# A change to a kernel

A Trainium2 kernel in raw Bass. Each change is traced through the code before it is run; then its result is given, and at the end why.

## The inputs

From the reference program:

~~~python
D_MODEL = 1024
BATCH = 1
SEQ = 256
DEPTH = 2
HEAD_DIM = 64
N_HEADS = D_MODEL // HEAD_DIM
N_KV_HEADS = 4
GROUP = N_HEADS // N_KV_HEADS
ROPE_THETA = 10000.0
RMS_EPS = 1e-6
NEG_INF = -1e30
POS_INF = 1e30
IDX_HEADS = 8
IDX_DIM = HEAD_DIM
DSA_TOPK = 256
DSA_Q_BLOCK = 128
CMP_LEN = 32
CMP_STRIDE = 16
CMP_HIDDEN = 256
SLC_LEN = 64
SLC_TOPN = 16
WINDOW = 512
NSA_Q_BLOCK = 64
N_NSA_BRANCH = 3
D_FF = 256 * ((8 * D_MODEL // 3 + 255) // 256)
N_EXPERTS = 8
TOP_K_EXPERTS = 2
D_FF_EXPERT = 7 * D_MODEL // 2
N_A_LAYERS = max(1, DEPTH // 2)
N_B_LAYERS = DEPTH - N_A_LAYERS
N_DENSE_LAYERS = (DEPTH + 1) // 2
N_MOE_LAYERS = DEPTH // 2
A_WIDTHS = (N_HEADS * HEAD_DIM, N_KV_HEADS * HEAD_DIM, N_KV_HEADS * HEAD_DIM, IDX_HEADS * IDX_DIM, IDX_DIM, IDX_HEADS)
A_IN = sum(A_WIDTHS)
B_IN = N_HEADS * HEAD_DIM + N_NSA_BRANCH * N_HEADS
KV_WIDTH = 2 * N_NSA_BRANCH * N_KV_HEADS * HEAD_DIM
F32 = jnp.float32
DEPTH_2 = 1
GRID_W = 64
CTX_LEN = 256
D_MIX = D_MODEL
def setup_inputs(seed=0):
    out = dict(first_inputs(seed))
    for name, value in second_inputs(seed + 1).items():
        if name != "x":
            out[name + "_2"] = value
    return out
def setup_inputs(seed=0):
    import zlib
    import numpy as np
    out = dict(_drawn_inputs(seed))
    spreads = {}
    factors = {'kv_gain': 3.488,
     'b_kv_ada': 8.0,
     'g_post_ffn_2': 4.748,
     'conv_b_2': 8.0,
     'mlstm_skip_2': 3.585,
     'b_router_group_2': 2.72,
     'b_router_expert_2': 8.0}
    for name, (base, spread) in spreads.items():
        noise = np.random.default_rng([zlib.crc32(name.encode()), seed]).standard_normal(out[name].shape)
        drawn = base * np.exp(spread * noise) if base else spread * noise
        out[name] = jnp.asarray(drawn.astype(out[name].dtype))
    for name, factor in factors.items():
        out[name] = (out[name] * factor).astype(out[name].dtype)
    return out
~~~

## The kernel

This version passes the check below. Parts that the changes do not touch are left out, as marked.

~~~python
import math
from contextlib import ExitStack
import numpy as np
import concourse.bass as bass
from concourse import mybir
F32 = mybir.dt.float32
I32 = mybir.dt.int32
ACT = mybir.ActivationFunctionType
ALU = mybir.AluOpType
AX = mybir.AxisListType.X
P = 128
D = 1024
KT = D // P
T = 256
# ... lines 15 to 27 left out
MH = 4
# ... lines 29 to 36 left out
RR = (1, 2, 3, 4, 5)
TABLE = 32
assert E2 + 2 * T // 64 < TABLE
PACK = [
# ... lines 41 to 47 left out
    ("router", KT * E1), ("router2", KT * 20), ("brouter2", 20), ("pe_k", 16), ("pe_v", 16),
# ... lines 49 to 60 left out
def program(nc, A, out):
    with ExitStack() as ctx:
# ... lines 63 to 75 left out
        uT = sb("uT", [P, KT, T])
# ... lines 77 to 88 left out
        psum = ctx.enter_context(nc.psum_tensor("psum", [P, 8, 512], F32))
# ... lines 90 to 95 left out
        def ar(o, n):
            return arena[:, o:o + n]
# ... lines 98 to 113 left out
        oT = ar(8192, 2048).rearrange("p (a n) -> p a n", a=8)
        cmp_src = [ar(11296, 1280).rearrange("p (g n) -> p g n", g=5), ar(8192, 1280).rearrange("p (g n) -> p g n", g=5)]
        hid60 = ar(10240, 240).rearrange("p (v c n) -> p v c n", v=2, c=2)
        kcT = ar(10480, 60).rearrange("p (g n) -> p g n", g=4)
        vc = ar(10540, 256).rearrange("p (g n) -> p g n", g=4)
        grow, wrow = ar(7168, 512), ar(7680, 512)
        rows_by_slot = ar(9728, D)
        sg = ar(8192, 1024).rearrange("p (i a n) -> p i a n", i=2, a=2)
        hid = ar(9216, 1024).rearrange("p (i a n) -> p i a n", i=2, a=2)
        zs = ar(0, 1024).rearrange("p (a n) -> p a n", a=4)
        sincos = uk
        q2 = ar(1024, 2048).rearrange("p (a n) -> p a n", a=4)
# ... lines 126 to 132 stand in the diff
        state0 = ar(8208, 8 * 129).rearrange("p (j n) -> p j n", j=8)
        kw = ar(9240, 512).rearrange("p (i t n) -> p i t n", i=2, t=2)
        qc = ar(9752, 258).rearrange("p (i n) -> p i n", i=2)
        uf = ar(10272, 1024).rearrange("p (a n) -> p a n", a=4)
        pack2 = ar(11296, NPACK2)
        v2 = sq.rearrange("p a n -> p (a n)").rearrange("p (a n) -> p a n", a=4)
        score = sb("score", [P, 3, T])
        prob = sb("prob", [P, 3, T])
        probT = sb("probT", [P, 2, 2, P])
        nmx = sb("nmx", [P, 3, 4])
        rsum = sb("rsum", [P, 4, 4])
# ... lines 144 to 189 left out
        res = sem("results")
        act_took = sem("act_took"); dve_took = sem("dve_took")
# ... lines 192 to 194 left out
        s_hT = sem("h_ready")
        s_ang = sem("angles_ready"); s_trig = sem("trig_ready")
        s_sq = sem("squares_ready"); s_shift = sem("blocks_shifted"); s_norm = sem("normed"); s_part = sem("blocks_scaled")
        s_sqc = sem("context_squares"); s_normc = sem("context_normed")
# ... lines 199 to 206 left out
        s_hid = sem("hidden_ready"); s_dn = sem("down_done"); s_y = sem("y_taken")
# ... lines 208 to 211 left out
        s_ctxT = sem("context_ready"); s_pad = sem("pads_zero"); s_blk = sem("blocks_ready")
# ... lines 213 to 223 left out
        def add(name, src, a, b, rel=None, slot=None):
# ... lines 225 to 239 left out
        for n, (c0, c1) in enumerate(((0, 512), (512, 1024), (1024, 1536), (1536, 2048), (2048, 2120))):
# ... lines 241 to 266 left out
        for n, (c0, c1) in enumerate(((0, 512), (512, 1024), (1024, 1072))):
# ... lines 268 to 277 left out
        for n in range(2):
            add_cols(f"win2.{n}", A["w_in_2"][0], 512 * n, 512 * n + 512)
# ... lines 280 to 282 left out
        add_cols("win2.2", A["w_in_2"][0], 1024, 1536)
# ... lines 284 to 288 left out
        for n, nm in enumerate([f"ada0.{c}" for c in range(12)] + [f"{n}.{c}" for n, _, c in ada_rest]):
            freed[nm] = (s_acc, n + 1)
        jobs = []
        taken = {"A": 0, "V": 0}
        took_sem = {"A": act_took, "V": dve_took}
        seen = {"A": 0, "V": 0}
        mark = {}
        def open_job(pe, label, who):
            n = len(jobs)
            if n >= len(RR):
                _, w, k = jobs[n - len(RR)]
                pe.wait_ge(took_sem[w], k)
            taken[who] += 1
            jobs.append((label, who, taken[who]))
            mark.setdefault(label, []).append((took_sem[who], taken[who]))
            return psum[:, RR[n % len(RR)], :], mark[label][-1]
        def next_job(eng, label, who):
            n = [i for i, j in enumerate(jobs) if j[1] == who][seen[who]]
            assert jobs[n][0] == label, (jobs[n], label)
            seen[who] += 1
            eng.wait_ge(res, n + 1)
            return psum[:, RR[n % len(RR)], :]
        def b3(ap, a):
            return ap.rearrange("p (a n) -> p a n", a=a)
        def bc(ap, a):
            return ap.rearrange("p (a n) -> p a n", a=1).to_broadcast([ap.shape[0], a, ap.shape[1]])
# ... lines 315 to 329 left out
        def srange(j, t):
            return (0, P * (t + 1)) if j < MH else (P * t, T)
# ... lines 332 to 335 left out
        def M2(i, which):
            return mods[:, 112:208].rearrange("p (a w) -> p a w", w=2)[:, KT * i:KT * i + KT, which]
        ctx_sq = ar(6160, 2048).rearrange("p (k n) -> p k n", k=KT)
        root_c, rstd_c = trig[:, 0, :], trig[:, 1, :]
# ... lines 340 to 345 left out
        def _(pe):
            def chunk(name):
                slot, val, a, b = place[name]
                pe.wait_ge(land[slot], val)
                return ring[:, slot, 0:a * b].rearrange("p (a b) -> p a b", a=a)
            def column_sums(n, acc, base):
                pe.wait_ge(s_acc, n)
                for j in range(4):
                    for r in range(0, P, 32):
                        mm = pe.matmul(psum[r:r + 32, 0, base + j:base + j + 1], acc[:, P * j + r:P * j + r + 32],
                                       ones[:, 0:1], start=True, stop=True, skip_group_check=True)
                mm.then_inc(s_sums, 1)
            def ada2_step(s):
# ... lines 359 to 361 left out
                for k in ((0,), (1,), (2, 3), (4, 5), (6, 7), ())[i]:
                    if k == 0:
                        ada2_step.w = [chunk(f"ada2.{3 * p + x}") for x in range(3)]
# ... lines 365 to 372 left out
            def ada2_columns():
                pe.wait_ge(s_rowc, 12)
                for x in range(3):
                    b, _ = open_job(pe, "acol", "V")
# ... lines 377 to 381 left out
                    mm.then_inc(res, 1)
            def norm():
                b, _ = open_job(pe, "ms", "A")
# ... lines 385 to 389 left out
                mm.then_inc(res, 1)
            norm.n = 0
            def shifted(base, k):
                if base is not None:
                    pe.wait_ge(s_shift, base + k + 1)
            def proj(label, who, wt, c0, nblk, X, rows=P, last=False, kt=KT, base=None):
                b, took = open_job(pe, label, who)
                for j in range(nblk):
                    for k in range(kt):
                        if j == 0:
                            shifted(base, k)
                        mm = pe.matmul(b[0:rows, T * j:T * j + T], wt[:, k, c0 + P * j:c0 + P * j + rows],
                                       X[:, k, :], start=(k == 0), stop=(k == kt - 1))
                mm.then_inc(res, 1)
                return took
            def tokproj(label, who, wt, c0, w, X):
# ... lines 406 to 410 left out
                mm.then_inc(res, 1)
# ... lines 412 to 414 left out
            def transposes_in(rows, signal, val):
                pe.wait_ge(signal, val)
                for t in range(NT):
                    for g in range(2):
# ... lines 419 to 422 left out
                        mm.then_inc(res, 1)
            def rope_unit(kind, r):
                pe.wait_ge(*mark["raw"][r])
                src = raw[:, r % 2]
                if kind == "pair":
                    b, _ = open_job(pe, "rot", "V")
                    pe.matmul(b, pk("rot"), src, start=True, stop=True).then_inc(res, 1)
                elif kind in ("dup", "vdup"):
                    for j in range(2):
                        for m in (("dup", "rotdup") if kind == "dup" else ("dup",)):
# ... lines 433 to 435 left out
                            mm.then_inc(res, 1)
                else:
                    for m in ("dup0", "rotdup0"):
                        b, _ = open_job(pe, m, "V")
                        pe.matmul(b[:, 0:T], pk(m)[0:HD, :], src[0:HD, 0, :], start=True, stop=True).then_inc(res, 1)
            def attention(kind, ks, vs, extra=None):
                units, base = att_units(kind), att_base[kind]
# ... lines 443 to 450 left out
                def turns(u):
                    g, t, br, L = units[u]
                    nk, w = -(-L // P), min(P, L)
                    pe.wait_ge(s_exp, base + u + 1)
# ... lines 455 to 460 left out
                def products(u):
                    g, t, br, L = units[u]
                    nk, w = -(-L // P), min(P, L)
                    pe.wait_ge(s_turned, base + u + 1)
                    if base + u:
                        pe.wait_ge(s_pvread, base + u)
# ... lines 467 to 487 left out
                for s in range(n + 2):
                    if s + 1 < n:
                        if s:
                            pe.wait_ge(s_scored, base + s)
# ... lines 492 to 542 left out
            def settle():
                pe.wait_ge(act_took, taken["A"])
                pe.wait_ge(dve_took, taken["V"])
# ... lines 546 to 549 left out
            def router(X, w, E, base):
                b, _ = open_job(pe, "router", "V")
                wr = pk(w, KT)
                for t in range(NT):
                    for k in range(KT):
                        if t == 0:
                            shifted(base, k)
                        mm = pe.matmul(b[:, E * t:E * t + E], X[:, k, P * t:P * t + P], wr[:, k, :],
                                       start=(k == 0), stop=(k == KT - 1))
                mm.then_inc(res, 1)
            def routing(m, X):
                M = mix[m]
                for t in range(NT):
                    for g in range(2):
# ... lines 564 to 566 left out
                        mm.then_inc(res, 1)
# ... lines 568 to 574 left out
                pe.matmul(b[:, 2 * E:3 * E], ones[:], a[:, 1, :], start=False, stop=True).then_inc(res, 1)
                pe.wait_ge(s_lg, m + 1)
                for o in (54, 46):
# ... lines 578 to 581 left out
                    mm.then_inc(res, 1)
# ... lines 583 to 591 left out
            def first_mixture():
# ... lines 593 to 606 left out
                pe.wait_ge(*mark["byt"][-1])
# ... lines 608 to 658 left out
            def second_mixture():
# ... lines 660 to 674 left out
                pe.wait_ge(*mark["byt"][-1])
# ... lines 676 to 725 left out
            w = chunk("win.0")
            proj("raw", "A", w, 0, 2, uT, base=0)
            proj("raw", "A", w, 256, 2, uT)
            frees("win.0")
            rope_unit("pair", 0)
            w = chunk("win.1")
            proj("raw", "A", w, 0, 2, uT)
            rope_unit("pair", 1)
            proj("raw", "A", w, 256, 2, uT)
            frees("win.1")
            rope_unit("pair", 2)
            w = chunk("win.2")
            proj("raw", "A", w, 0, 2, uT)
# ... lines 739 to 742 left out
            w = chunk("win.3")
            proj("raw", "A", w, 0, 2, uT)
            rope_unit("pair", 5)
            proj("raw", "A", w, 256, 2, uT)
            frees("win.3")
            rope_unit("pair", 6)
            w = chunk("win.4")
            proj("raw", "A", w, 0, 1, uT, rows=HD)
# ... lines 751 to 756 left out
            for t in range(NT):
                L = P * (t + 1)
                for h in range(IDX_H):
                    b, _ = open_job(pe, "I", "A")
                    r = (h % 2) * HD
                    pe.matmul(b[:, 0:L], iqT[r:r + HD, h // 2, P * t:P * t + P], ikd[r:r + HD, 0:L],
                              start=True, stop=True).then_inc(res, 1)
            pe.wait_ge(*mark["v"][0])
# ... lines 765 to 767 left out
            for n in range(2):
                w = chunk(f"wout.{n}")
                for i in range(2):
                    proj("mix", "V", w, 256 * i, 2, oT)
# ... lines 772 to 785 left out
            pe.wait_ge(s_y, 1)
            norm()
            w = chunk("wkv.0")
            proj("raw", "A", w, 0, 2, uk, base=16)
            proj("raw", "A", w, 256, 2, uk)
            frees("wkv.0")
            rope_unit("dup", 8)
            w = chunk("wkv.1")
            proj("raw", "A", w, 0, 2, uk)
# ... lines 795 to 798 left out
            w = chunk("wkv.2")
            proj("raw", "A", w, 0, 2, uk)
# ... lines 801 to 803 left out
            for n, nm in enumerate(("w1k", "w1v")):
                w = chunk(nm)
                b, _ = open_job(pe, "w1", "A")
# ... lines 807 to 813 left out
                mm.then_inc(res, 1)
                frees(nm)
            w2k, w2v = pk("w2k", 2), pk("w2v", 2)
            pe.wait_ge(*mark["w1"][1])
            b, _ = open_job(pe, "kc", "V")
            for cb in range(2):
                mm = pe.matmul(b[:, 0:60], w2k[:, cb, :], hid60[:, 0, cb, :], start=(cb == 0), stop=(cb == 1))
            mm.then_inc(res, 1)
            b, _ = open_job(pe, "vc", "V")
# ... lines 823 to 826 left out
            mm.then_inc(res, 1)
            w = chunk("wq.0")
            pe.wait_ge(s_norm, 3)
            proj("raw", "A", w, 0, 2, uT)
            proj("raw", "A", w, 256, 2, uT)
            frees("wq.0")
            rope_unit("pair", 12)
            w = chunk("wq.1")
            proj("raw", "A", w, 0, 2, uT)
            rope_unit("pair", 13)
            proj("raw", "A", w, 256, 2, uT)
            frees("wq.1")
            rope_unit("pair", 14)
            w = chunk("wq.2")
# ... lines 841 to 844 left out
            pe.wait_ge(*mark["vc"][0])
            pe.wait_ge(*mark["v"][2])
# ... lines 847 to 850 left out
                       lambda w, j, g: vt[0:w, 1, j, HD * g:HD * g + HD]], ada2_step)
            pe.wait_ge(s_otook, 8)
            for n in range(2):
                w = chunk(f"bout.{n}")
                for i in range(2):
                    proj("mix", "V", w, 256 * i, 2, oT)
                frees(f"bout.{n}")
            norm()
            ada2_columns()
            router(uT, "router", E1, 32)
            routing(0, uT)
# ... lines 862 to 868 stand in the diff
                    b, _ = open_job(pe, "xT", "V")
                    for k in range(4):
                        mm = pe.transpose(b[:, P * k:P * k + P], w[:, t, P * (4 * g + k):P * (4 * g + k) + P], ident)
                    mm.then_inc(res, 1)
# ... lines 873 to 901 stand in the diff
                    for sgm in range(2):
                        mm = pe.matmul(b[:, T * sgm:T * sgm + T], bd[:, P * j:P * j + P], xm[:, j, sgm, 1:1 + T],
                                       start=True, stop=True)
                    mm.then_inc(res, 1)
            for tt_ in range(4):
                b, _ = open_job(pe, "vtok", "A")
                for j in range(MH):
                    o = 1 + P * (tt_ % 2)
                    mm = pe.matmul(b[:, P * j:P * j + P], xm[:, j, tt_ // 2, o:o + P], bdv[:, P * j:P * j + P],
                                   start=True, stop=True)
                mm.then_inc(res, 1)
            pe.wait_ge(s_act2, 4)
            for label, bd in (("q2", bdq), ("k2", bdk)):
                for j in range(MH):
                    b, _ = open_job(pe, label, "A")
                    pe.matmul(b, bd[:, P * j:P * j + P], act2[:, j, :], start=True, stop=True).then_inc(res, 1)
            for tt_ in range(2):
                b, _ = open_job(pe, "ktok", "A")
                for j in range(MH):
                    mm = pe.matmul(b[:, P * j:P * j + P], act2[:, j, T + P * tt_:T + P * tt_ + P], bdk[:, P * j:P * j + P],
                                   start=True, stop=True)
                mm.then_inc(res, 1)
            wif = pk("wif").rearrange("p (b i n) -> p b i n", b=12, i=2)
            b, _ = open_job(pe, "gate8", "V")
            for n, X in enumerate((v2, q2, k2)):
                pe.wait_ge(*mark[("v2", "q2", "k2")[n]][3])
                for j in range(MH):
                    for i in range(2):
                        mm = pe.matmul(b[32 * i:32 * i + 8, :], wif[:, 4 * ((n + 2) % 3) + j, i, :], X[:, j, :],
                                       start=(n == 0 and j == 0), stop=(n == 2 and j == 3), skip_group_check=True)
            mm.then_inc(res, 1)
            w = chunk("win2.2")
            proj("uf", "A", w, 0, 2, uT)
            proj("uf", "A", w, 256, 2, uT)
            frees("win2.2")
            pe.wait_ge(s_decay, 1)
            pe.wait_ge(s_lat, 1)
            b, _ = open_job(pe, "gcols", "V")
# ... lines 940 to 943 left out
            pe.matmul(b[:, 32:40], cols[0:8, 60:61].to_broadcast([8, P]), ident[0:8, 0:8], start=True,
                      stop=True).then_inc(res, 1)
            pe.wait_ge(s_p2, 16)
            dc = pk2("dftc")
            for i in range(2):
                b, _ = open_job(pe, "cw", "A")
                mm = pe.matmul(b, dc[:, P * i:P * i + P], pk2("wfour"), start=True, stop=True)
                mm.then_inc(res, 1)
            def gate_scores(b, j, t):
                s0, s1 = srange(j, t)
                m = pk("causal", NT) if j < MH else pk2("anticausal", NT)
                pe.matmul(b[:, 0:s1 - s0], ident[0:8, j:j + 1].to_broadcast([8, P]), rstd[0:8, s0:s1], start=True, stop=False)
                return pe.matmul(b[:, 0:s1 - s0], ident, m[:, t, s0:s1], start=False, stop=True)
            for j in range(8):
                b, _ = open_job(pe, "c0", "A")
# ... lines 959 to 961 left out
                mm.then_inc(res, 1)
            pe.wait_ge(*mark["c0"][7])
            units = mlstm_units()
            for s in range(len(units) + 3):
                if s < len(units):
                    j, t = units[s]
                    s0, s1 = srange(j, t)
                    b, _ = open_job(pe, "r2", "A")
                    gate_scores(b, j, t).then_inc(res, 1)
                    b, _ = open_job(pe, "qk", "V")
                    pe.matmul(b[:, 0:s1 - s0], q2[:, j % 4, P * t:P * t + P], k2[:, j % 4, s0:s1], start=True,
                              stop=True).then_inc(res, 1)
                if 2 <= s < len(units) + 2:
# ... lines 975 to 977 left out
                    b, _ = open_job(pe, "sT", "A")
# ... lines 979 to 981 left out
                    mm.then_inc(res, 1)
                if s >= 3:
# ... lines 984 to 986 left out
                    b, _ = open_job(pe, "num", "V")
                    pe.wait_ge(*mark["sT"][u])
# ... lines 989 to 992 left out
                    pe.matmul(b[:, 256:385], q2[:, j % 4, P * t:P * t + P], state0[:, j, :], start=True,
                              stop=True).then_inc(res, 1)
            pe.wait_ge(*mark["uf"][1])
            pe.wait_ge(*mark["cw"][1])
            for t in range(NT):
                for i in range(2):
                    b, _ = open_job(pe, "ab", "A")
# ... lines 1000 to 1002 left out
                    mm.then_inc(res, 1)
            pe.wait_ge(*mark["ab"][3])
            dt_ = (pk2("dftt", 2), pk2("dfts", 2))
            for gp in range(2):
                b, _ = open_job(pe, "fT", "A")
# ... lines 1008 to 1013 left out
                mm.then_inc(res, 1)
            pe.wait_ge(s_hn, 1)
            for hp in range(2):
                b, _ = open_job(pe, "hT", "V")
# ... lines 1018 to 1020 left out
                mm.then_inc(res, 1)
            pe.wait_ge(s_m, 1)
            pe.wait_ge(*mark["fT"][1])
            for n in range(2):
                w = chunk(f"out2.{n}")
                for i in range(2):
                    b, _ = open_job(pe, "y", "A")
                    for jj in range(2):
                        for k in range(KT):
                            X = sq[:, k, :] if k < 4 else uf[:, k - 4, :]
                            mm = pe.matmul(b[:, T * jj:T * jj + T], w[:, k, 256 * i + P * jj:256 * i + P * jj + P], X,
                                           start=(k == 0), stop=(k == KT - 1))
                    mm.then_inc(res, 1)
# ... lines 1034 to 1040 stand in the diff
            second_mixture()
            pe.wait_ge(s_y, 6)
            norm()
            pe.wait_ge(s_hT, 32)
            for t in range(NT):
                for g in range(2):
                    b, _ = open_job(pe, "oT", "V")
                    for k in range(4):
                        mm = pe.transpose(b[:, P * k:P * k + P], hT[:, 4 * g + k, P * t:P * t + P], ident)
                    mm.then_inc(res, 1)
        @block.scalar
        def _(act):
            def copy_job(label, dst, view):
                b = next_job(act, label, "A")
                act.activation(dst, view(b), ACT.Copy).then_inc(act_took, 1)
            def norm(X, ready):
# ... lines 1057 to 1059 left out
                for i in range(4):
                    act.wait_ge(*ready(i))
                    act.activation(sq[:, 2 * i:2 * i + 2, :], X[:, 2 * i:2 * i + 2, :], ACT.Square).then_inc(s_sq, 1)
                b = next_job(act, "ms", "A")
                act.activation(root[:], b[:, 0:T], ACT.Sqrt, bias=epsc[:, 0:1]).then_inc(act_took, 1)
            norm.n = 0
            def h_pairs(v):
                return lambda i: (s_hT, 4 * v - 3 + i)
            def shift(dst, s, signal=None):
                for k in range(KT):
                    shift.n += 1
                    act.wait_ge(s_part, shift.n)
                    act.activation(dst[:, k, :], dst[:, k, :], ACT.Identity, bias=s[:, k:k + 1]).then_inc(s_shift, 1)
                if signal is not None:
                    act.wait_ge(s_shift, shift.n)
                    act.sem_inc(signal, 1)
            shift.n = 0
            def raws(r, rows=P, n=2):
                if r >= 2:
                    act.wait_ge(s_rope, r - 1)
                copy_job("raw", raw[0:rows, r % 2, 0:n, :], lambda b: b3(b, 2)[0:rows, 0:n, :])
            def attention(kind):
                units, base, heads = att_units(kind), att_base[kind], {"dsa": 0, "nsa": 4}[kind]
                n = len(units)
                def exponentials(u):
                    L = units[u][3]
                    x = expo[u % 3].rearrange("p (j n) -> p j n", j=4)
                    act.wait_ge(s_scored, base + u + 1)
# ... lines 1088 to 1092 left out
                def turned_copy(u):
                    L = units[u][3]
                    nk, w = -(-L // P), min(P, L)
                    act.wait_ge(s_turn, base + u + 1)
# ... lines 1097 to 1102 left out
                def heads_copy(g):
                    act.wait_ge(s_oT, heads + g + 1)
                    act.activation(oT[:, 2 * g:2 * g + 2, :], b3(psum[:, 1 + g, :], 2), ACT.Copy).then_inc(s_otook, 1)
# ... lines 1106 to 1115 left out
            def silu(half, n):
                for h in range(n):
# ... lines 1118 to 1120 left out
                    act.activation(sg[:, h % 2], b3(psum[:, h % 2, :], 2), ACT.Silu).then_inc(s_sg, 1)
# ... lines 1122 to 1124 left out
            def routing(m):
                for t in range(NT):
                    for g in range(2):
                        if m == 0:
                            copy_job("byt", by_token[:, t, 512 * g:512 * g + 512], lambda b: b)
                        else:
                            spread = by_token[:, t, :].rearrange("p (k n) -> p n k", k=KT)[:, HD * g:HD * g + HD, :]
                            copy_job("byt", spread, lambda b: b.rearrange("p (n k) -> p n k", k=KT))
                for dst in (grow, wrow):
                    copy_job("gr", dst, lambda b: b)
# ... lines 1135 to 1157 left out
            def second_mixture():
                M = mix[1]
                act.sem_inc(M.yA, 1)
# ... lines 1161 to 1172 left out
            act.dma_start(posi[:], A["positions"][0:1, :].to_broadcast([P, T])).then_inc(s_pos, 16)
# ... lines 1174 to 1177 left out
            shift(uT, M(0), s_norm)
# ... lines 1179 to 1182 left out
            copy_job("v", vt[:, 0], lambda b: b3(b, 2))
# ... lines 1184 to 1186 left out
            for t in range(NT):
                L = P * (t + 1)
                for h in range(IDX_H):
                    b = next_job(act, "I", "A")
# ... lines 1191 to 1196 left out
            shift(uT, M(3), s_norm)
            silu(0, HALVES0)
            norm(hT, h_pairs(3))
            shift(uk, M(12))
            shift(uT, M(6), s_norm)
# ... lines 1202 to 1204 left out
            copy_job("v", vt[:, 0], lambda b: b3(b, 2))
            raws(11)
            copy_job("v", vt[:, 1], lambda b: b3(b, 2))
            for n in range(2):
                b = next_job(act, "w1", "A")
# ... lines 1210 to 1215 left out
                ins.then_inc(act_took, 1)
            for r in range(12, 16):
                raws(r)
            b = next_job(act, "gates", "A")
            act.activation(gates[:], b[:, 0:96].rearrange("p (t n) -> p t n", t=2), ACT.Sigmoid).then_inc(act_took, 1)
            attention("nsa")
            norm(hT, h_pairs(4))
            shift(uT, M(9), s_norm)
            act.dma_start(sincos[:], A["sincos"][:, :, :]).then_inc(s_sc, 16)
            act.dma_start(pack2, A["pack2"][:, :]).then_inc(s_p2, 16)
            top(1)
# ... lines 1227 to 1243 stand in the diff
                if i == 0:
                    for j in range(MH):
                        act.wait_ge(s_conv, j + 1)
                        act.activation(act2[:, j, :], act2[:, j, :], ACT.Silu).then_inc(s_act2, 1)
            for j in range(MH):
                copy_job("v2", v2[:, j, :], lambda b: b)
            for i in range(4):
                copy_job("vtok", vtok[:, i, :, 0:P], lambda b: b3(b, 4))
            for dst, label in ((q2, "q2"), (k2, "k2")):
                for j in range(MH):
                    copy_job(label, dst[:, j, :], lambda b: b)
            for i in range(2):
                copy_job("ktok", ktok[:, i], lambda b: b3(b, 4))
# ... lines 1257 to 1260 left out
            copy_job("uf", uf[:, 0:2, :], lambda b: b3(b, 2))
            act.wait_ge(s_rows, 1)
            act.activation(t1r[0:8, 1, :], t1r[0:8, 1, :], ACT.Exp, bias=cols[0:8, 61:62]).then_inc(s_decay, 1)
            copy_job("uf", uf[:, 2:4, :], lambda b: b3(b, 2))
            for i in range(2):
                copy_job("cw", cw[:, i], lambda b: b3(b, 4))
            for j in range(8):
                copy_job("c0", state0[:, j, :], lambda b: b[:, 0:129])
# ... lines 1269 to 1271 left out
            for s in range(len(units) + 2):
                if s < len(units):
                    j, t = units[s]
                    s0, s1 = srange(j, t)
                    b = next_job(act, "r2", "A")
# ... lines 1277 to 1280 left out
                if s >= 2:
# ... lines 1282 to 1285 left out
                    if u >= 2:
                        act.wait_ge(*mark["num"][u - 2])
                    b = next_job(act, "sT", "A")
                    act.activation(probT[:, u % 2, 0:n, :], b3(b, 4)[:, 0:n, :], ACT.Copy).then_inc(act_took, 1)
            for t in range(NT):
                for i in range(2):
                    copy_job("ab", abv[:, t, i], lambda b: b3(b, 4))
            act.wait_ge(s_var, 1)
            act.activation(cols[:, 0:8], cols[:, 0:8], ACT.Sqrt, bias=epsc[:, 0:1]).then_inc(s_std, 1)
            for i in range(2):
                copy_job("fT", uf[:, 2 * i:2 * i + 2, :], lambda b: b3(b, 2))
            for i in range(4):
                copy_job("y", yT[:, 2 * i:2 * i + 2, :], lambda b: b3(b, 2))
            norm(yT, lambda i: mark["y"][i])
            norm(hT, h_pairs(7))
            shift(uT, M2(3, 0), s_norm)
# ... lines 1302 to 1308 left out
            norm(yT, lambda i: (s_y, 3 + i))
        @block.vector
        def _(dve):
            count = {}
            def V(ins, s=None):
                s = s or vec
                count[s] = count.get(s, 0) + 1
                ins.then_inc(s, 1)
                dve.wait_ge(s, count[s])
# ... lines 1318 to 1321 left out
            def scaled(dst, X, g, r):
                for k in range(KT):
                    stt(dst[:, k, :], X[:, k, :], g[:, k:k + 1], r, ALU.mult, ALU.mult).then_inc(s_part, 1)
            def norm(n, X, outs):
                dve.wait_ge(*mark["ms"][n])
                V(dve.reciprocal(rstd[:], root[:]))
                for dst, g in outs:
                    scaled(dst, X, g, rstd[:])
                count[s_norm] = count.get(s_norm, 0) + 1
            def mods_from(n, chunks, src0, w, bias, rep):
# ... lines 1332 to 1334 left out
                V(stt(m, o, float(D), bias.rearrange("p (a b) -> p a b", b=1).to_broadcast([P, w // rep, rep]), ALU.mult, ALU.add), s_mod)
# ... lines 1336 to 1344 left out
            def G(i):
                return gsc[:, KT * i:KT * i + KT]
            def rope_pair(dst, src, src_ready, n=2):
                b = next_job(dve, "rot", "V")
                dve.wait_ge(*src_ready)
                V(tt(b3(tmp[:, 0], 2), b3(b, 2), bc(trig[:, 1, :], 2), ALU.mult), dve_took)
                V(tt(b3(tmp[:, 1], 2), src, bc(trig[:, 0, :], 2), ALU.mult))
                return tt(dst, b3(tmp[:, 0], 2), b3(tmp[:, 1], 2), ALU.add)
            def rope_dup(dst, names=("dup", "rotdup"), n=2):
                b = next_job(dve, names[0], "V")
                w = n * T
                V(tt(b3(tmp[:, 1, 0:w], n), b3(b[:, 0:w], n), bc(trig[:, 0, :], n), ALU.mult), dve_took)
                b = next_job(dve, names[1], "V")
                V(tt(b3(tmp[:, 0, 0:w], n), b3(b[:, 0:w], n), bc(trig[:, 1, :], n), ALU.mult), dve_took)
                return tt(dst, b3(tmp[:, 0, 0:w], n), b3(tmp[:, 1, 0:w], n), ALU.add)
            def residual(gate, before=None):
                for i in range(4):
                    if before:
                        before(i)
                    b = next_job(dve, "mix", "V")
                    V(stt(hT[:, 2 * i, :], b[:, 0:T], gate[:, 2 * i:2 * i + 1], hT[:, 2 * i, :], ALU.mult, ALU.add))
                    V(stt(hT[:, 2 * i + 1, :], b[:, T:2 * T], gate[:, 2 * i + 1:2 * i + 2], hT[:, 2 * i + 1, :],
                          ALU.mult, ALU.add), dve_took)
                    dve.sem_inc(s_hT, 1)
            def ada2_columns():
                for x in range(3):
                    b = next_job(dve, "acol", "V")
# ... lines 1372 to 1375 left out
                    V(ins, dve_took)
            def attention(kind, masks, gate=None):
                units, base = att_units(kind), att_base[kind]
                nbr = 3 if gate is not None else 1
                def scored(u):
                    g, t, br, L = units[u]
                    dve.wait_ge(s_qk, base + u + 1)
# ... lines 1383 to 1385 left out
                def combine(u):
                    g, t, br, L = units[u]
                    dve.wait_ge(s_pv, base + u + 1)
# ... lines 1389 to 1396 left out
                    rb = r.rearrange("p (h o) -> p h o", o=1).to_broadcast([P, 4, HD])
# ... lines 1398 to 1406 left out
                    if nbr == 1:
                        dve.sem_inc(s_o, 1)
# ... lines 1409 to 1413 left out
            def ffn_static(half, n):
                for h in range(n):
# ... lines 1416 to 1419 left out
                    N(tt(hid[:, h % 2], sg[:, h % 2], b3(psum[:, 2 + h % 2, :], 2), ALU.mult), s_hid)
# ... lines 1421 to 1441 left out
            def first_mixture():
# ... lines 1443 to 1446 left out
                dve.sem_inc(M.s, 1)
# ... lines 1448 to 1478 left out
            def second_mixture():
# ... lines 1480 to 1486 left out
                dve.sem_inc(M.selg, 1)
                dve.sem_inc(M.yV, 1)
# ... lines 1489 to 1512 left out
            def add_sums(gate):
                for j in range(KT):
                    ins = stt(hT[:, j, :], psum[:, 4 + j // 2, T * (j % 2):T * (j % 2) + T], gate[:, j:j + 1], hT[:, j, :],
                              ALU.mult, ALU.add)
                    if j % 2:
                        V(ins)
                        dve.sem_inc(s_hT, 1)
                dve.sem_inc(s_y, 1)
            def first_max(oh, lg, shape, m, w):
                V(dve.tensor_reduce(m, lg, AX, ALU.max))
                V(tt(oh, lg, m.to_broadcast(shape), ALU.is_equal))
                V(tt(w, oh, pk("rank", 1)[:, :, 0:shape[-1]].to_broadcast(shape), ALU.mult))
                V(dve.tensor_reduce(cols3(40), w, AX, ALU.max))
                V(tt(oh, w, cols3(40).to_broadcast(shape), ALU.is_equal))
            def cols3(o):
                return cols[:, o:o + NT].rearrange("p (t a) -> p t a", a=1)
            def top2(m, lg, factor=None):
                M = mix[m]
                E, N = M.E, M.N
# ... lines 1532 to 1547 left out
                b = next_job(dve, "rank", "V")
                rkc = small[:, 7:10, 16:16 + E]
                V(ts(rkc, b[:, 0:3 * E].rearrange("p (a n) -> p a n", a=3), float(D), None, ALU.mult), dve_took)
                cnt, tiles, incl, base = rkc[:, 2, :], small[:, 4, 0:E], small[:, 4, 16:16 + E], small[:, 4, 32:32 + E]
# ... lines 1552 to 1557 left out
                V(tt(base, incl, tiles, ALU.subtract))
                V(ts(base, base, float(N), None, ALU.mult))
                V(tt(rkc[:, 0:2, :], rkc[:, 0:2, :], bc(base, NT), ALU.add))
                for i, oh in enumerate((oh1, oh2)):
# ... lines 1562 to 1578 left out
            def rope_staggered(n, g):
                b = next_job(dve, "dup", "V")
                V(tt(b3(tmp[:, 1], 2), b3(b, 2), bc(trig[:, 0, :], 2), ALU.mult), dve_took)
                b = next_job(dve, "rotdup", "V")
                V(tt(b3(tmp[:, 0], 2), b3(b, 2), bc(trig[:, 1, :], 2), ALU.mult), dve_took)
                return staggered(n, g, lambda dst, p, c: tt(dst, b3(tmp[:, 0], 2)[p, :, c], b3(tmp[:, 1], 2)[p, :, c], ALU.add))
# ... lines 1585 to 1588 left out
            for t in range(NT):
                for g in range(2):
                    b = next_job(dve, "xT", "V")
                    V(dve.tensor_copy(hT[:, 4 * g:4 * g + 4, P * t:P * t + P], b3(b, 4)), dve_took)
            dve.sem_inc(s_hT, 4)
# ... lines 1594 to 1597 left out
            gain(G(0), M(1), pk("attn_gain")[:, 0:KT])
            norm(0, hT, [(uT, G(0))])
# ... lines 1600 to 1606 left out
            for i, (turn, lift) in enumerate(((0.25, math.pi / 2), (0.0, 0.0))):
# ... lines 1608 to 1615 left out
            dve.sem_inc(s_ang, 1)
            dve.wait_ge(s_trig, 1)
            for i in range(4):
                V(rope_pair(qT[:, 2 * i:2 * i + 2, :], raw[:, i % 2], mark["raw"][i]), s_rope)
# ... lines 1620 to 1624 left out
            V(rope_pair(iqT[:, 0:2, :], raw[:, 1], mark["raw"][5]), s_rope)
            V(rope_pair(iqT[:, 2:4, :], raw[:, 0], mark["raw"][6]), s_rope)
            b = next_job(dve, "iw", "V")
            V(ts(iw[:], b[:, 0:16].rearrange("p (t n) -> p t n", t=2), IDX_H ** -0.5 * HD ** -0.5, None, ALU.mult), dve_took)
            V(rope_dup(b3(ikd, 1), ("dup0", "rotdup0"), 1), s_rope)
            causal = pk("causal", NT)
            for t in range(NT):
                L = P * (t + 1)
                for h in range(IDX_H):
                    i = IDX_H * t + h
                    dve.wait_ge(*mark["I"][i])
# ... lines 1636 to 1650 left out
            gain(G(1), M(4), pk("ffn_gain")[:, 0:KT])
            norm(1, hT, [(uT, G(1))])
# ... lines 1653 to 1660 left out
            gain(G(2), M(13), pk("kv_gain"))
            gain(G(3), M(7), pk("attn_gain")[:, KT:2 * KT])
            gain(G(4), M(10), pk("ffn_gain")[:, KT:2 * KT])
            norm(2, hT, [(uk, G(2)), (uT, G(3))])
            for n, terms in enumerate(("pe_k", "pe_v")):
# ... lines 1666 to 1669 left out
            dve.sem_inc(s_xb, 1)
            for i in range(2):
                b = next_job(dve, "dup", "V")
                V(staggered(1, 2 * i, lambda dst, p, c: dve.tensor_copy(dst, b3(b, 2)[p, :, c])), dve_took)
            dve.sem_inc(s_xb, 1)
            dve.sem_inc(s_rope, 1)
# ... lines 1676 to 1680 left out
            b = next_job(dve, "kc", "V")
            V(dve.tensor_copy(kcT, b3(b[:, 0:60], 4)), dve_took)
            b = next_job(dve, "vc", "V")
            V(dve.tensor_copy(vc[0:NCMP], b3(b[0:NCMP, 0:256], 4)), dve_took)
            for i in range(4):
                V(rope_pair(qT[:, 2 * i:2 * i + 2, :], raw[:, i % 2], mark["raw"][12 + i]), s_rope)
            dve.wait_ge(*mark["gates"][0])
            attention("nsa", [pk("cmpneg", NT), causal, causal], gates)
            residual(M(8))
            norm(3, hT, [(uT, G(4))])
            ada2_columns()
            gain(G(5), M2(1, 0), pk("g_pre_mix"))
            gain(G(6), M2(1, 1), pk("g_pre_mix"))
            V(tt(G(7), M2(2, 0), pk("g_post_mix"), ALU.mult))
            gain(G(8), M2(4, 0), pk("g_pre_ffn"))
            V(tt(G(9), M2(5, 0), pk("g_post_ffn"), ALU.mult))
            b = next_job(dve, "router", "V")
            lg = small[:, 0:2, 32:32 + E1]
            V(dve.tensor_copy(lg, b[:, 0:2 * E1].rearrange("p (t n) -> p t n", t=2)), dve_took)
# ... lines 1700 to 1710 stand in the diff
                ins = stt(uT[:, k, :], hT[:, k, :], pk("final_gain")[:, k:k + 1], rstd[:], ALU.mult, ALU.mult)
            N(ins, s_norm)
            dve.wait_ge(s_norm, 5)
            dve.wait_ge(s_sc, 16)
            for i in range(4):
                V(tt(hT[:, 2 * i:2 * i + 2, :], uT[:, 2 * i:2 * i + 2, :], sincos[:, 2 * i:2 * i + 2, :], ALU.add))
# ... lines 1717 to 1725 stand in the diff
                for j in range(MH):
                    ins = tt(bd[:, P * j:P * j + P].rearrange("p (m o) -> p m o", o=4),
                             pk2("blkmask").rearrange("p (m o) -> p m o", o=1).to_broadcast([P, 32, 4]),
                             wb[:, i, j:j + 1, :].to_broadcast([P, 32, 4]), ALU.mult)
# ... lines 1730 to 1736 stand in the diff
                V(stt(o, xm[:, j, :, 2:2 + T], cv[:, 2, j:j + 1], o, ALU.mult, ALU.add), s_conv)
            V(dve.memset(vtok[:, :, :, P:P + 1], 1.0))
            V(dve.memset(root[:], 1.0))
            R = slice(0, 8)
            b = next_job(dve, "gate8", "V")
            V(ts(lfr[R], b3(b, 2)[32:40], pk("bif")[32:40, 1:2], None, ALU.add))
            V(ts(igr[R], b3(b, 2)[R], pk("bif")[R, 0:1], None, ALU.add), dve_took)
            V(ts(t1r[R], lfr[R], -1.0, None, ALU.mult))
            V(tt(t1r[R], t1r[R], lfr[R], ALU.min), s_soft)
            dve.wait_ge(s_softd, 2)
            V(stt(lfr[R], lfr[R], 0.0, t1r[R], ALU.min, ALU.subtract))
# ... lines 1748 to 1765 left out
            b = next_job(dve, "gcols", "V")
# ... lines 1767 to 1769 left out
            V(dve.tensor_copy(gc[:, 2, 0:8], b[:, 32:40]), dve_took)
            wk, bcol, m0 = gc[:, 0, :], gc[:, 1, :].rearrange("p (t n) -> p t n", t=2), gc[:, 2, 0:8]
            for j in range(8):
                if j >= 2:
                    dve.wait_ge(*mark["c0"][j - 2])
                if j == 0:
                    dve.wait_ge(*mark["ktok"][1])
# ... lines 1777 to 1779 left out
            dve.wait_ge(dve_took, count[dve_took])
# ... lines 1781 to 1794 left out
            for s in range(len(units) + 3):
                if s < len(units):
                    j, t = units[s]
                    s0, s1 = srange(j, t)
                    b = next_job(dve, "qk", "V")
                    dve.wait_ge(*mark["r2"][s])
                    V(stt(prob[:, s % 3, 0:s1 - s0], b[:, 0:s1 - s0], M_SCALE, score[:, s % 3, 0:s1 - s0], ALU.mult, ALU.mult,
                          accum_out=cols[:, 80 + s % 4:81 + s % 4]), dve_took)
                    dve.sem_inc(s_sm, 1)
                if s >= 3:
                    u = s - 3
                    j, t = units[u]
                    b = next_job(dve, "num", "V")
# ... lines 1808 to 1815 left out
                    V(tt(qc[:, u % 2, 0:P], b[:, 0:P], qc[:, u % 2, 0:P], ALU.add), dve_took)
                    o = hsum[:, t, j % 4, :]
                    if j < MH:
# ... lines 1819 to 1835 left out
            for hp in range(2):
                b = next_job(dve, "hT", "V")
                for i in range(2):
# ... lines 1839 to 1841 left out
                    V(ins, dve_took if i else None)
                    V(tt(sq[:, h, :], tmp[:, 1, 0:T], zs[:, h, :], ALU.mult))
            dve.sem_inc(s_m, 1)
            def norm_residual(n, X, g):
                dve.wait_ge(*mark["ms"][n])
                V(dve.reciprocal(rstd[:], root[:]))
                V(tt(xn[:], X[:], bc(rstd[:], KT), ALU.mult))
                for k in range(KT):
                    ins = stt(hT[:, k, :], xn[:, k, :], g[:, k:k + 1], hT[:, k, :], ALU.mult, ALU.add)
                    if k % 2:
                        V(ins)
                        dve.sem_inc(s_hT, 1)
                dve.sem_inc(s_norm, 1)
            norm_residual(6, yT, G(7))
            norm(7, hT, [(uT, G(8))])
            b = next_job(dve, "router", "V")
            lg20 = small[:, 11:12, 0:40].rearrange("p a (t n) -> p (a t) n", t=2)
            V(tt(lg20, b[:, 0:40].rearrange("p (t n) -> p t n", t=2), bc(pk("brouter2"), 2), ALU.add), dve_took)
# ... lines 1860 to 1862 left out
            V(tt(small[:, 5:7, 0:4], lg20[:, :, 0:4], cols3(50).to_broadcast(shape), ALU.subtract), s_top)
# ... lines 1864 to 1868 left out
            for t in range(NT):
                V(tt(lge[:, t].rearrange("p (g i) -> p g i", i=4), lg20[:, t, 4:20].rearrange("p (g i) -> p g i", i=4),
                     ohg[:, t].rearrange("p (g i) -> p g i", i=1).to_broadcast([P, 4, 4]), ALU.add))
            top2(1, lge, cols3(52))
            second_mixture()
            for i in range(4):
                V(dve.tensor_copy(yT[:, 2 * i:2 * i + 2, :], b3(psum[:, 4 + i, :], 2)))
                dve.sem_inc(s_y, 1)
            norm_residual(8, yT, G(9))
            for t in range(NT):
                for g in range(2):
                    b = next_job(dve, "oT", "V")
                    V(dve.tensor_copy(uk_rows[:, t, 512 * g:512 * g + 512], b), dve_took)
            dve.sem_inc(s_fin, 1)
        @block.gpsimd
        def _(pool):
            base = att_base["nsa"]
            for u, (g, t, br, L) in enumerate(att_units("nsa")):
# ... lines 1887 to 1890 left out
                pool.wait_ge(s_pvread, base + u + 1)
# ... lines 1892 to 1895 left out
        def _(sp):
# ... lines 1897 to 1958 left out
            for r in (1, 2, 0):
                if r == 0:
                    sp.wait_ge(s_m, 1)
                    sp.wait_ge(*mark["fT"][1])
# ... lines 1963 to 2063 left out
    A = {n: nc.dram_tensor(f"in_{n}", a.shape, mybir.dt.from_np(a.dtype), kind="ExternalInput").ap()
         for n, a in arrays.items()}
# ... lines 2066 to 2069 left out
~~~

## The check

Each version is built for the chip and then run in the instruction-level simulator with its race detector on. The run must end, and the outputs must be finite and agree with the reference within bounds. A version can fail by a data race, a semaphore race, a deadlock, NaN or inf, wrong values, a read of memory that it has not written, or a refusal by the build. The simulator fills memory that was never written with NaN and refuses most reads of bytes that still belong to an earlier tile.

## Change 1, to the kernel above

~~~diff
--- before.py
+++ after.py
@@ -126,7 +126,7 @@
         yT = uk
         ktok = ar(3072, 1024).rearrange("p (t h n) -> p t h n", t=2, h=4)
         hsum = ktok
-        ctxT = ar(4096, 2048).rearrange("p (a n) -> p a n", a=8)
+        ctxX = ar(4096, 8 * 257).rearrange("p (a n) -> p a n", a=8)
         vtok = ar(4096, 4 * 4 * 129).rearrange("p (t h n) -> p t h n", t=4, h=4)
         k2 = ar(6160, 2048).rearrange("p (a n) -> p a n", a=4)
         xm = ar(8208, 4 * 2 * 258).rearrange("p (a s n) -> p a s n", a=4, s=2)
@@ -862,7 +862,7 @@
             settle()
             zero_sums()
             first_mixture()
-            pe.wait_ge(s_y, 2)
+            pe.wait_ge(s_hT, 18)
             w = chunk("ctx2")
             for t in range(NT):
                 for g in range(2):
@@ -873,29 +873,31 @@
             frees("ctx2")
             norm()
             b, _ = open_job(pe, "msc", "A")
-            pe.wait_ge(s_sqc, 1)
+            pe.wait_ge(s_sqc, 4)
             for k in range(KT):
                 mm = pe.matmul(b[:, 0:T], ones[:], ctx_sq[:, k, :], start=(k == 0), stop=(k == KT - 1))
             mm.then_inc(res, 1)
+            w = chunk("win2.0")
+            pe.wait_ge(*mark["xT"][-1])
+            def context(j):
+                b, _ = open_job(pe, "xmc", "V")
+                for k in range(KT):
+                    mm = pe.matmul(b[:, 0:T + 1], w[:, k, P * j:P * j + P], ctxX[:, k, :], start=(k == 0), stop=(k == KT - 1))
+                mm.then_inc(res, 1)
+            context(0)
             norm()
-            pe.wait_ge(s_normc, 1)
-            w = chunk("win2.0")
-            for j in range(MH):
-                b, _ = open_job(pe, "xm", "A")
-                for sgm, X in enumerate((uT, ctxT)):
-                    for k in range(KT):
-                        if j == 0 and sgm == 0:
-                            shifted(48, k)
-                        mm = pe.matmul(b[:, T * sgm:T * sgm + T], w[:, k, P * j:P * j + P], X[:, k, :],
-                                       start=(k == 0), stop=(k == KT - 1))
-                mm.then_inc(res, 1)
+            for j in range(1, MH):
+                context(j)
+            proj("xm", "A", w, 0, 2, uT, base=40)
+            proj("xm", "A", w, 256, 2, uT)
             frees("win2.0")
             w = chunk("win2.1")
             proj("z", "A", w, 0, 2, uT)
             proj("z", "A", w, 256, 2, uT)
             frees("win2.1")
             pe.wait_ge(s_blk, 1)
-            pe.wait_ge(*mark["xm"][3])
+            pe.wait_ge(*mark["xm"][1])
+            pe.wait_ge(*mark["xmc"][3])
             for label, bd, dst in (("v2", bdv, v2),):
                 for j in range(MH):
                     b, _ = open_job(pe, label, "A")
@@ -1034,7 +1036,7 @@
                 frees(f"out2.{n}")
             norm()
             norm()
-            router(uT, "router2", 20, 56)
+            router(uT, "router2", 20, 48)
             routing(1, uT)
             settle()
             zero_sums()
@@ -1227,17 +1229,20 @@
             routing(0)
             act.wait_ge(s_tab, 1)
             first_mixture()
+            rows_in = [n for n, j in enumerate(jobs) if j[0] == "xT"][-4:]
+            for i, n in enumerate(rows_in):
+                t, g = i // 2, i % 2
+                act.wait_ge(res, n + 1)
+                act.activation(ctx_sq[:, 4 * g:4 * g + 4, P * t:P * t + P], b3(psum[:, RR[n % len(RR)], :], 4),
+                               ACT.Square).then_inc(s_sqc, 1)
             norm(hT, h_pairs(5))
-            act.wait_ge(s_ctxT, 1)
-            act.activation(ctx_sq, ctxT, ACT.Square).then_inc(s_sqc, 1)
             b = next_job(act, "msc", "A")
             act.activation(root_c, b[:, 0:T], ACT.Sqrt, bias=epsc[:, 0:1]).then_inc(act_took, 1)
             norm(hT, h_pairs(6))
-            shift(ctxT, M2(0, 1), s_normc)
             shift(uT, M2(0, 0), s_norm)
             act.wait_ge(s_pad, 1)
-            for j in range(MH):
-                copy_job("xm", xm[:, j, :, 1:1 + T], lambda b: b3(b, 2))
+            for i in range(2):
+                copy_job("xm", xm[:, 2 * i:2 * i + 2, 0, 1:1 + T], lambda b: b3(b, 2))
             for i in range(2):
                 b = next_job(act, "z", "A")
                 act.activation(zs[:, 2 * i:2 * i + 2, :], b3(b, 2), ACT.Silu).then_inc(act_took, 1)
@@ -1700,11 +1705,14 @@
             top2(0, lg)
             first_mixture()
             add_sums(M(11))
+            V(dve.memset(xm[:, :, :, 0:T + 2:T + 1], 0.0), s_pad)
+            V(dve.tensor_copy(ctxX[:, :, T:T + 1], M2(0, 1).rearrange("p (k a) -> p k a", a=1)))
             for t in range(NT):
                 for g in range(2):
                     b = next_job(dve, "xT", "V")
-                    V(dve.tensor_copy(ctxT[:, 4 * g:4 * g + 4, P * t:P * t + P], b3(b, 4)), dve_took)
-            dve.sem_inc(s_ctxT, 1)
+                    dve.wait_ge(s_sqc, 2 * t + g + 1)
+                    V(tt(ctxX[:, 4 * g:4 * g + 4, P * t:P * t + P], b3(b, 4),
+                         G(6)[:, 4 * g:4 * g + 4].rearrange("p (k a) -> p k a", a=1).to_broadcast([P, 4, P]), ALU.mult), dve_took)
             dve.wait_ge(*mark["ms"][4])
             V(dve.reciprocal(rstd[:], root[:]))
             for k in range(KT):
@@ -1717,9 +1725,15 @@
                 dve.sem_inc(s_hT, 1)
             dve.wait_ge(*mark["msc"][0])
             V(dve.reciprocal(rstd_c, root_c))
-            scaled(ctxT, ctxT, G(6), rstd_c)
+            def context(j):
+                b = next_job(dve, "xmc", "V")
+                o = xm[:, j, 1, 1:1 + T]
+                V(tt(o, b[:, 0:T], rstd_c, ALU.mult))
+                V(tt(o, o, b[:, T:T + 1].to_broadcast([P, T]), ALU.add), dve_took)
+            context(0)
             norm(5, hT, [(uT, G(5))])
-            V(dve.memset(xm[:], 0.0), s_pad)
+            for j in range(1, MH):
+                context(j)
             wb = pk("wblk").rearrange("p (w j o) -> p w j o", w=3, j=4)
             dve.wait_ge(s_p2, 16)
             for i, bd in enumerate((bdq, bdk, bdv)):
@@ -1730,7 +1744,7 @@
             V(ins, s_blk)
             cv = pk("conv_w", 3)
             for j in range(MH):
-                dve.wait_ge(*mark["xm"][j])
+                dve.wait_ge(*mark["xm"][j // 2])
                 o = act2[:, j, :].rearrange("p (s n) -> p s n", s=2)
                 V(ts(o, xm[:, j, :, 1:1 + T], cv[:, 1, j:j + 1], pk("conv_b")[:, j:j + 1], ALU.mult, ALU.add))
                 V(stt(o, xm[:, j, :, 0:T], cv[:, 0, j:j + 1], o, ALU.mult, ALU.add))
~~~

### Trace

1. Hunks in order.
 - Arena: `ctxT` (4096, 2048 words) becomes `ctxX` (4096, 8*257 = 2056 words).
 - PE: the wait before the context transposes goes from `s_y` 2 to `s_hT` 18. `s_sqc` goes from 1 to 4. Four `xmc` jobs (257 columns) replace the context half of `xm`, and `xm` becomes two `proj` jobs with base 40. The `s_normc` wait goes, and v2 waits for `xm[1]` and `xmc[3]`.
 - PE: the `router2` base goes from 56 to 48.
 - ACT: four Squares straight from the xT banks into `ctx_sq`. The `s_ctxT` wait and the context shift go, and there are two `xm` copies.
 - DVE: the pad memset moves up and shrinks. A shift column and scaled xT copies go to `ctxX`. `context(j)` writes `xm[:, j, 1]`. The conv waits on `xm[j // 2]`.

2. Space. `ctxX` covers 4096 to 6152. `ctx_sq` starts at 6160, and `vtok` (4096 to 6160) already spans the eight extra words. Does `vtok` overwrite `ctxX` while PE reads it? The DVE memset of `vtok` follows `context(3)`, which waited for the `xmc` 3 result. ACT's `vtok` copies wait for later `res` counts. The skill page on TensorE states that matmuls start and complete in program order, so the later count covers the `xmc` reads. Earlier arena users near word 6144 are partly in left-out lines.

3. `s_hT` 18 and the banks. Counts: 4 at the start, 8 after the first residual, 12 after the first `add_sums`, 16 after `residual(M(8))`. This agrees with `h_pairs(4)` waiting for 13 to 16. The second `add_sums` raises 17 to 20, one per odd j. At 18, j = 0..3 are done, so banks 4 and 5 (`psum[:, 4 + j // 2`) have been read, with `V(ins)` waiting for completion before each `sem_inc`. Banks 6 and 7 may still be under DVE reads. Can an xT job land there? `RR = (1, 2, 3, 4, 5)` has neither, so no bank conflict arises. Banks 1 to 3 served the mixture, whose DVE part precedes `add_sums`.

4. ACT and DVE on one xT bank. Two readers of one bank at once would be a collision. ACT waits `res` n+1, squares, then increments `s_sqc`. DVE does `dve.wait_ge(s_sqc, 2 * t + g + 1)`: values 1, 2, 3, 4 for (0,0), (0,1), (1,0), (1,1), matching i = 2t+g. A reopened bank waits `dve_took`, raised after the DVE read and so after ACT's. `rows_in` takes the last four "xT" entries; the printed DVE consumers are the four opening jobs and these four. `jobs` is already filled, since the tensor block is traced first.

5. `ctx_sq` (6160 to 8208) overlaps `grow` and `wrow` (7168 to 8192). Without the `s_ctxT` wait, could the Square overwrite live routing rows? The chain is DVE mixture, `s_hT` 18, PE transpose, `res`, ACT. What remains of `add_sums` touches only PSUM, the gate and `hT`. PE's own mixture reads precede the transposes. The order holds.

6. Early pad memset. `xm` is 8208 to 10272, overlapping `sg`, `hid` and part of `rows_by_slot` (9728 to 10752). The memset follows `add_sums`, which needs the mixture's finished sums; the exact wait for them is in left-out lines. The slice `0:T + 2:T + 1` is 0:258:257, giving indices 0 and 257, both pads. The body is no longer zeroed: segment 0 is fully written by ACT at 1:257 for two j per copy, segment 1 by `context(j)` for j = 0..3. Every element the conv reads has a writer.

7. Job order and slots, with the first context xT as x. PE opens xT x..x+3 (V), ms x+4 (A), msc x+5 (A), xmc0 x+6 (V), ms x+7 (A), xmc1..3 x+8..x+10 (V), xm x+11, x+12 (A). DVE consumes xT ×4, xmc0, xmc1..3, then gate8. ACT consumes ms, msc, ms, xm ×2, z ×2. Labels line up. Each V job raises `dve_took` once: in `context` only the second `tt` carries it.

8. Deadlock. xmc1 (x+8) needs xT3 taken, xmc2 needs ms x+4, xmc3 needs msc, xm0 needs xmc0, xm1 needs ms x+7. DVE after the xT copies waits ms[4], makes `hT` 21 to 24, waits msc, then xmc0. PE reaches xmc0 before its second `norm()`, and xmc0 needs only win2.0 and the last xT. ACT's squares for that norm need `hT` up to 24, which DVE produces before xmc0. DVE's `norm(5)` then waits ms[5], already reachable. No cycle. The chunk wait for win2.0 moved earlier, but still after `frees("ctx2")`; the load lines are left out.

9. Shift counters. Shifts of 8: `uT` 0, `uT` 8, `uk` 16, `uT` 24, `uT` 32, then the mixer `uT` at 40 and the last at 48. DVE loses `scaled(ctxT...)` (8 of `s_part`) and ACT loses the matching shift (8 of `s_shift`), so `shift.n` still agrees. Bases 40 and 48 fit. `s_normc` and `s_ctxT` have no printed waiter left.

10. Values. Old: W·(x·G(6)·rstd_c + shift). New: `ctxX` holds x·G(6), with `M2(0, 1)` in column 256. The product is then multiplied by `rstd_c`, which is per token and equal on all partitions from the `ones` matmul, and column 256 is added. `rstd_c` depends only on the token column, so it commutes with the contraction over channels. Is the shift column wrongly scaled? `tt(o, b[:, 0:T], rstd_c` leaves column T alone, and the second `tt` adds it unscaled. Algebra is equal.

11. Legality. 257 fp32 columns fit a bank of 512. Each `tt` has one PSUM input: `b[:, 0:T]` with `rstd_c`, `o` with `b[:, T:T + 1]`, and xT with `G(6)`. The PSUM page allows one. The in-place `tt` uses identical patterns, and each `V` waits, so the DVE read-after-write hazard is covered. PE sees `ctxX` through `mark["xT"][-1]`, whose increment follows the waited copy of column T.

12. Readers of `xm`. PE waits `xm[1]` (both ACT copies, FIFO) and `xmc[3]` before v2. The conv at j = 0, 1 waits `xm[0]`, at 2, 3 `xm[1]`; DVE's own writes were waited for. ACT's `act_took` is cumulative, so the later wait covers the earlier copy.

13. Weighing. No fault was followed to a failure. The riskiest new access is PE writing xT banks while `add_sums` still runs, closed by `s_hT` 18 together with `RR` ending at bank 5. The remaining uncertainty is in left-out lines: arena neighbours, ring loading and the wait for the sums. The forecast is that the changed version passes.

Verdict before the run: it passes the check (chance of passing: 86 in 100).

### Result

The version passed the check. It also gave the right result on a Trainium2 chip.

## Why change 1 passed

A near version failed with a data race:

~~~text
PsumBankConflict: PSUM bank conflict (core 0): PE WRITE(psum) and the earlier DVE READ(psum) both use PSUM bank 5, partitions 0-31, and nothing orders them: the earlier instruction is DVE instruction #876 and engine PE is only synchronized with DVE instructions through #875.
[cut]
~~~

From that version to this one:

~~~diff
--- before.py
+++ after.py
@@ -863,5 +863,5 @@
             zero_sums()
             first_mixture()
-            pe.wait_ge(s_hT, 17)
+            pe.wait_ge(s_hT, 18)
             w = chunk("ctx2")
             for t in range(NT):
~~~

The place most exposed is the first context transposes on PE. They write banks from `RR = (1, 2, 3, 4, 5)` while DVE's `add_sums(M(11))` still reads `psum[:, 4 + j // 2`, that is banks 4 to 7, two j to a bank.

`s_hT` stands at 16 before that call. Each odd j does `V(ins)` and then `dve.sem_inc(s_hT, 1)`. So 17 means j = 0 and 1 are done and bank 4 has been read. The value 18 adds j = 2 and 3, so bank 5 has been read too. Banks 6 and 7 are not in `RR`, so `pe.wait_ge(s_hT, 18)` is the smallest sufficient count. The older wait on `s_y` 2 covered all eight j.

The near version waited for 17. Its message names a PE write and DVE read #876 in bank 5, with PE synchronized only through #875. The read is likely the j = 2 or j = 3 `stt`, and the write likely one of the four "xT" jobs; the message names neither line.

The deciding rule is in the message: nothing may leave two engines' accesses to one bank and 32-partition quadrant unordered. The Trainium skill's PSUM page agrees: two engines' accesses to one bank and 32-partition quadrant collide when they happen at the same time, and the hardware does not arbitrate. The near version on a chip is not run.

The trace in hindsight. The forecast was right. Step 3 decided it: it counted `s_hT` from 4 through 8, 12 and 16, placed j = 0..3 at 18, and set banks 4 and 5 against the end of `RR`. Recounted, those numbers hold, and so do the arena ends 6152, 6160 and 10272, the job slots x to x+12 and the shift bases 40 and 48.

Steps 2, 6 and 8 rested partly on left-out lines: earlier arena users, the mixture's wait for the sums, and the ring loads. The pass shows no race or hang from them in the simulator, and the chip run gave the right result.

To carry over. When a wait for the end of a PSUM drain is replaced by a wait on a partial count, list which banks each count value frees and check that every bank the next writer may be given is among them. Here 17 freed bank 4 only, and 18 freed bank 5 as well.
